# A change to a kernel

A Trainium2 kernel in Tile for eight cores. Each change is traced through the code before it is run; then its result is given, and at the end why.

## The inputs

From the reference program:

~~~python
D_MODEL = 1024
BATCH = 1
SEQ = 256
DEPTH = 1
D_MIX = D_MODEL
ATTN_WIDTH = D_MIX // 2
HGRN_WIDTH = D_MIX - ATTN_WIDTH
ATTN_HEAD_DIM = 64
N_Q_HEADS = ATTN_WIDTH // ATTN_HEAD_DIM
N_KV_HEADS = 2
KV_WIDTH = N_KV_HEADS * ATTN_HEAD_DIM
WINDOW = 128
ATTN_BLOCK = 128
HGRN_HEAD_DIM = 128
N_HGRN_HEADS = HGRN_WIDTH // HGRN_HEAD_DIM
HGRN_CHUNK = 64
N_EXPERTS = 32
TOP_K = 4
D_EXPERT = D_MODEL
SWIGLU_LIMIT = 7.0
SWIGLU_ALPHA = 1.702
LN_EPS = 1e-5
RMS_EPS = 1e-6
DEEPNORM_ALPHA = (2.0 * DEPTH) ** 0.25
DEEPNORM_BETA = (8.0 * DEPTH) ** -0.25
IN_WIDTHS = (ATTN_WIDTH, KV_WIDTH, KV_WIDTH, HGRN_WIDTH, HGRN_WIDTH, HGRN_WIDTH, HGRN_WIDTH, HGRN_WIDTH)
IN_COLS = sum(IN_WIDTHS)
IN_SPLITS = tuple(int(c) for c in np.cumsum(IN_WIDTHS)[:-1])
kernel_name = 'hymba_swa_hgrn2_moe_encoder'
_drawn_inputs = setup_float32
def setup_float32(seed: int = 0) -> dict:
    key = jax.random.key(0)
    ks = jax.random.split(key, 20)
    f32 = jnp.float32
    nrm = lambda k, shape, sc: jax.random.normal(k, shape, f32) * sc
    col_scale = jnp.concatenate([
        jnp.full((w,), sc, f32) for w, sc in zip(
            IN_WIDTHS, (1.0, 1.0, DEEPNORM_BETA, 1.0, DEEPNORM_BETA, 1.0, 1.0, 1.0))])
    return {
        'x': nrm(ks[0], (BATCH, SEQ, D_MODEL), 1.0),
        'emb_ln_g': 1.0 + nrm(ks[1], (D_MODEL,), 0.02),
        'emb_ln_b': nrm(ks[2], (D_MODEL,), 0.02),
        'w_in': nrm(ks[3], (DEPTH, D_MODEL, IN_COLS), D_MODEL ** -0.5) * col_scale,
        'attn_sink': nrm(ks[4], (DEPTH, N_Q_HEADS), 0.5),
        'hgrn_lb_logits': nrm(ks[5], (2, DEPTH + 1, HGRN_WIDTH), 0.1),
        'hgrn_norm_g': 1.0 + nrm(ks[6], (DEPTH, HGRN_WIDTH), 0.02),
        'w_out': nrm(ks[7], (DEPTH, D_MIX, D_MODEL), D_MIX ** -0.5 * DEEPNORM_BETA),
        'ln1_g': 1.0 + nrm(ks[8], (DEPTH, D_MODEL), 0.02),
        'ln1_b': nrm(ks[9], (DEPTH, D_MODEL), 0.02),
        'w_router': nrm(ks[10], (DEPTH, D_MODEL, N_EXPERTS), D_MODEL ** -0.5),
        'b_router': nrm(ks[11], (DEPTH, N_EXPERTS), 0.01),
        'w_up': nrm(ks[12], (DEPTH, N_EXPERTS, D_MODEL, 2 * D_EXPERT), D_MODEL ** -0.5),
        'b_up': nrm(ks[13], (DEPTH, N_EXPERTS, 2 * D_EXPERT), 0.01),
        'w_down': nrm(ks[14], (DEPTH, N_EXPERTS, D_EXPERT, D_MODEL), D_EXPERT ** -0.5 * DEEPNORM_BETA),
        'b_down': nrm(ks[15], (DEPTH, N_EXPERTS, D_MODEL), 0.01),
        'ln2_g': 1.0 + nrm(ks[16], (DEPTH, D_MODEL), 0.02),
        'ln2_b': nrm(ks[17], (DEPTH, D_MODEL), 0.02),
    }
def setup_float32(seed=0):
    import zlib
    import numpy as np
    out = dict(_drawn_inputs(seed))
    spreads = {}
    factors = {'attn_sink': 4.59,
     'hgrn_norm_g': 4.64,
     'b_router': 2.935,
     'b_up': 8.0,
     'b_down': 8.0,
     'ln2_g': 2.864,
     'ln2_b': 2.874}
    for name, (base, spread) in spreads.items():
        noise = np.random.default_rng([zlib.crc32(name.encode()), seed]).standard_normal(out[name].shape)
        drawn = base * np.exp(spread * noise) if base else spread * noise
        out[name] = __import__('jax').numpy.asarray(drawn.astype(out[name].dtype))
    for name, factor in factors.items():
        out[name] = (out[name] * factor).astype(out[name].dtype)
    return out
def setup_inputs():
    return {k: jnp.asarray(v).astype(jnp.bfloat16) for k, v in setup_float32(0).items()}
~~~

## The kernel

This version passes the check below. Lines that stand in the diff are not repeated here, as marked.

~~~python
from contextlib import ExitStack
import numpy as np
import concourse.bass as bass
from concourse import mybir
from concourse.kernels.custom_comms.mesh import (
    tile_mesh_allgather_device,
    tile_mesh_alltoall_device,
)
BF = mybir.dt.bfloat16
FH = mybir.dt.float16
F32 = mybir.dt.float32
ALU = mybir.AluOpType
ACT = mybir.ActivationFunctionType
AX = mybir.AxisListType
RG = [list(range(8))]
ALPHA = 2.0 ** 0.25
LN_EPS = 1e-5
RMS_EPS = 1e-6
CAP = 64
NBUF = 7
CORES = ("core_a", "core_b", "hbm")
def input_shard_spec():
    return {
        "w_up": (None, CORES, None, None),
        "b_up": (None, CORES, None),
        "w_down": (None, CORES, None, None),
        "b_down": (None, CORES, None),
    }
def _bf16(a):
    import ml_dtypes
    return np.ascontiguousarray(a).astype(ml_dtypes.bfloat16)
# ... lines 32 to 38 stand in the diff
    for i in range(2):
# ... lines 40 to 50 stand in the diff
    for k, v in parts.items():
        v = np.asarray(v, dtype=np.float32)
        offs[k] = (o, v.shape[1])
        cols.append(v)
        o += v.shape[1]
    return _bf16(np.concatenate(cols, 1)), offs
def kernel(tc, ins, outs):
    nc = tc.nc
    out = outs[0]
    pid = nc.sync.partition_id()
    head = pid // 2
    half = pid - head * 2
    cb_np, co = _const_bf16()
    p = np.arange(128)
    cf_np = np.concatenate(
        [np.eye(128), ((p[:, None] % 32) == (p[None, :] % 32)) / 1024.0], 1
    ).astype(np.float32)
    sl_np = np.array([[2.0 ** -(h + 1)] for h in range(8)], np.float32)
    cb_d = nc.inline_tensor(cb_np, name="k_cb")
    cf_d = nc.inline_tensor(cf_np, name="k_cf")
    sl_d = nc.inline_tensor(sl_np, name="k_sl")
    x = ins["x"][0]
    w_in = ins["w_in"][0].rearrange("(k p) f -> p k f", p=128)
    wu_d = ins["w_up"][0]
    wd_d = ins["w_down"][0]
# ... lines 76 to 91 stand in the diff
        for i in range(2):
            nc.sync.dma_start(out=xt[:, i], in_=x[128 * i:128 * i + 128, :])
        cb = cst.tile([128, cb_np.shape[1]], BF, name="cb")
        nc.scalar.dma_start(out=cb[:], in_=cb_d[:, :])
        cf = cst.tile([128, 256], F32, name="cf")
        nc.scalar.dma_start(out=cf[:], in_=cf_d[:, :])
        def C(name):
            o, n = co[name]
            return cb[:, o:o + n]
        ident = C("ident")
        identf = cf[:, 0:128]
        identh_t = cst.tile([128, 128], FH, name="identh")
# ... lines 104 to 161 stand in the diff
                us = [wts.tile([128, 8, 1024], BF, tag="w", name="wunit") for _ in range(2)]
                for k in range(8):
                    for e in range(2):
                        r0 = 128 * k
                        if part < 2:
                            src = wu_d[2 * q + e, r0:r0 + 128, 1024 * part:1024 * part + 1024]
                        else:
# ... lines 169 to 180 stand in the diff
        st = sb.tile([128, 2, 2, 6], F32, name="st")
        mv = sb.tile([128, 2, 2], F32, name="mv")
        ve = sb.tile([128, 2], F32, name="ve")
        rs0 = sb.tile([128, 2], F32, name="rs0")
        for i in range(2):
            for j in range(2):
                nc.vector.bn_stats(out=st[:, i, j], in_=xt[:, i, 512 * j:512 * j + 512])
            nc.vector.bn_aggr(out=mv[:, i], in_=st[:, i].rearrange("p a b -> p (a b)"))
            nc.vector.tensor_scalar_add(ve[:, i:i + 1], mv[:, i, 1:2], LN_EPS)
            nc.gpsimd.tensor_tensor(rs0[:, i:i + 1], ve[:, i:i + 1], nhalf[:, 0:1], ALU.pow)
# ... lines 191 to 220 stand in the diff
            t = mm([n, 256], F32, name=name)
# ... lines 222 to 238 stand in the diff
            for k in range(8):
                nc.tensor.matmul(
# ... lines 241 to 348 stand in the diff
        nc.vector.tensor_mul(cat[H], op[H], rr[H])
        sinkf = cst.tile([128, 1], F32, name="sinkf")
        nc.vector.tensor_copy(sinkf[:], sinkb[:])
        bias = sb.tile([128, 2, 256], F32, name="bias")
        nc.gpsimd.tensor_scalar(
            bias[:].rearrange("p a b -> p (a b)"), C("nd"), slope[:], None, ALU.mult
        )
        scp = mm([128, 2, 256], F32, name="scp")
        for i in range(2):
            nc.tensor.matmul(scp[:, i], qT[:, 128 * i:128 * i + 128], kT[:], start=True, stop=True)
        sc = sb.tile([128, 2, 256], F32, name="sc")
        nc.vector.tensor_add(sc[:], scp[:], bias[:])
        mx = sb.tile([128, 2], F32, name="mx")
        nc.vector.tensor_reduce(mx[:], sc[:], AX.X, ALU.max)
        nc.vector.tensor_scalar(mx[:], mx[:], sinkf[:], -1.0, ALU.max, ALU.mult)
        den = sb.tile([128, 2], F32, name="den")
        es = sb.tile([128, 2], F32, name="es")
        pe = sb.tile([128, 2, 256], F32, name="pe")
        pb = sb.tile([128, 2, 256], FH, name="pb")
        for i in range(2):
            nc.scalar.activation(pe[:, i], sc[:, i], ACT.Exp, bias=mx[:, i:i + 1], accum_out=den[:, i:i + 1])
        nc.scalar.activation(es[:], mx[:], ACT.Exp, bias=sinkf[:])
        nc.vector.tensor_add(den[:], den[:], es[:])
        nc.vector.reciprocal(den[:], den[:])
        for i in range(2):
            nc.vector.tensor_scalar_mul(pb[:, i], pe[:, i], den[:, i:i + 1])
        ptp = mm([128, 2, 256], FH, name="ptp")
        for j in range(2):
            for i in range(2):
                nc.tensor.transpose(ptp[:, j, 128 * i:128 * i + 128], pb[:, i, 128 * j:128 * j + 128], identh)
        pt = sb.tile([128, 2, 256], FH, name="pt")
        nc.scalar.copy(pt[:], ptp[:])
        aop = mm([64, 256], F32, name="aop")
# ... lines 382 to 396 stand in the diff
        part = f4.tile([128, 8, 256], FH, tag="f4", name="part")
        recv = f4.tile([128, 8, 256], FH, tag="f4", name="recv")
# ... lines 399 to 429 stand in the diff
                nc.tensor.matmul(sp[:], identh, src[:, R], start=R == 0, stop=R == 7)
            y = cst.tile([128, 256], F32, name=f"y{nm}")
            rs = cst.tile([128, 2], F32, name=f"rs{nm}")
            nc.vector.scalar_tensor_tensor(
                y[:], res[:], ALPHA, sp[:], ALU.mult, ALU.add, accum_out=rs[:, 0:1]
# ... lines 435 to 463 stand in the diff
        nc.vector.tensor_scalar_mul(nm[:], t8[:, 0:1], -1.0)
        ex = sb.tile([128, 32], F32, name="exg")
        nc.scalar.activation(ex[:], lg[:], ACT.Exp, bias=nm[:])
        gsum = sb.tile([128, 1], F32, name="gsum")
        nc.vector.scalar_tensor_tensor(ex[:], lg[:], t8[:, 3:4], ex[:], ALU.is_ge, ALU.mult, accum_out=gsum[:])
        nc.vector.reciprocal(gsum[:], gsum[:])
        gates = sb.tile([128, 8, 4], F32, name="gates")
        nc.vector.tensor_scalar_mul(gates[:].rearrange("p a b -> p (a b)"), ex[:], gsum[:])
        grec = cst.tile([128, 8, 4], F32, name="grec")
        tile_mesh_alltoall_device(tc, grec[:], gates[:], replica_groups=RG, stream="c")
        front.close()
        sb = stack.enter_context(tc.sbuf_pool(name="moe", bufs=1, reuse_waits="tile"))
        scr = stack.enter_context(tc.sbuf_pool(name="mscr", bufs=2, reuse_waits="tile"))
        mk = sb.tile([128, 8, 4], BF, name="mk")
        nc.vector.tensor_single_scalar(mk[:], grec[:], 0.0, ALU.is_gt)
        rkp = mm([128, 8, 4], F32, name="rkp")
        nc.tensor.matmul(rkp[:], C("lrank"), mk[:], start=True, stop=False, skip_group_check=True)
        for s in range(1, 8):
            nc.tensor.matmul(
                rkp[:, s:8], C("gones"), mk[:, 0:8 - s], start=False, stop=s == 7, skip_group_check=True
            )
        rk = sb.tile([128, 32], BF, name="rk")
        nc.vector.scalar_tensor_tensor(
            rk[:], rkp[:].rearrange("p a b -> p (a b)"), 1.0, mk[:].rearrange("p a b -> p (a b)"), ALU.add, ALU.mult
        )
        P = sb.tile([128, 8, 4 * CAP], FH, name="P")
        for R in range(8):
            nc.vector.tensor_tensor(
                P[:, R].rearrange("p (e s) -> p e s", e=4),
                rk[:, 4 * R:4 * R + 4].unsqueeze(2).to_broadcast([128, 4, CAP]),
# ... lines 494 to 506 stand in the diff
        evac(XT, xtp)
        PG = sb.tile([128, 8, 4 * CAP], FH, name="PG")
        for R in range(8):
            nc.gpsimd.tensor_mul(
                PG[:, R].rearrange("p (e s) -> p e s", e=4),
                P[:, R].rearrange("p (e s) -> p e s", e=4),
                grec[:, R].unsqueeze(2).to_broadcast([128, 4, CAP]),
            )
        scp_ = [mm([128, 8, 32], FH, name="scps") for _ in range(2)]
        SC = sb.tile([128, 2, 8, 32], FH, name="SC")
        for q in range(2):
            for R in range(8):
                nc.tensor.transpose(
                    scp_[q][:, R], PG[0:32, R, 128 * q:128 * q + 128], identh[0:32, 0:32], tile_position=(0, 0)
                )
            nc.vector.tensor_copy(SC[:, q], scp_[q][:])
        acc = None
        for q in range(2):
            a_all = sb.tile([128, 1024], FH, name=f"act{q}")
            for hf in range(2):
                u = units[q, hf]
                ups = [mm([128, 512], F32, name="ups") for _ in range(2)]
                for k in range(8):
                    for j in range(2):
                        for e in range(2):
                            nc.tensor.matmul(
                                ups[j][64 * e:64 * e + 64, :], XT[:, k, (2 * q + e) * 64:(2 * q + e) * 64 + 64],
                                u[e][:, k, 512 * j:512 * j + 512], start=k == 0, stop=False,
                                tile_position=(0, 64 * e), skip_group_check=True,
                            )
                for j in range(2):
# ... lines 538 to 545 stand in the diff
                    nc.vector.tensor_scalar_min(gl[:], ups[j][:, 0:512:2], 7.0)
                    sg = scr.tile([128, 256], F32, tag="sg", name="sg")
                    nc.scalar.activation(sg[:], gl[:], ACT.Sigmoid, scale=1.702)
                    li = scr.tile([128, 256], F32, tag="li", name="li")
                    nc.vector.tensor_scalar(li[:], ups[j][:, 1:512:2], 7.0, -7.0, ALU.min, ALU.max)
                    nc.vector.scalar_tensor_tensor(li[:], li[:], 1.0, gl[:], ALU.add, ALU.mult)
                    c0 = 512 * hf + 256 * j
                    nc.vector.tensor_mul(a_all[:, c0:c0 + 256], li[:], sg[:])
            aT = sb.tile([128, 8, 128], FH, name=f"aT{q}")
            for kk in range(2):
                tp = mm([128, 4, 128], FH, name="atp2")
                for k in range(4):
                    c0 = 128 * (4 * kk + k)
                    nc.tensor.transpose(tp[:, k], a_all[:, c0:c0 + 128], identh)
                nc.scalar.copy(aT[:, 4 * kk:4 * kk + 4], tp[:])
            wd = units[q, 2]
            yps = [mm([128, 512], F32, name="yps") for _ in range(2)]
# ... lines 563 to 570 stand in the diff
                    for e in range(2):
                        nc.tensor.matmul(
                            yps[j][64 * e:64 * e + 64, :], aT[:, k, 64 * e:64 * e + 64],
                            wd[e][:, k, 512 * j:512 * j + 512], start=False, stop=k == 7,
                            tile_position=(0, 64 * e), skip_group_check=True,
                        )
            Y = sb.tile([128, 1024], FH, name=f"Y{q}")
# ... lines 578 to 588 stand in the diff
        recv2 = sb.tile([128, 8, 256], FH, name="recv2")
# ... lines 590 to 598 stand in the diff
        for g in range(4):
            eng = nc.sync if g % 2 == 0 else nc.scalar
            eng.dma_start(out=ov[g], in_=fin[32 * g:32 * g + 32])
~~~

## The check

Each version is built for the chip and then run in the instruction-level simulator with its race detector on. The run must end, and the outputs must be finite and agree with the reference within bounds. A version can fail by a data race, a semaphore race, a deadlock, NaN or inf, wrong values, a read of memory that it has not written, or a refusal by the build. The simulator fills memory that was never written with NaN and refuses most reads of bytes that still belong to an earlier tile. Tile gives a tile its slot at its first write; tiles of one tag take their slots in the order in which the code first writes them, while other ready work may be reordered; a deadlock over slots is found when the kernel is built.

## Change 1, to the kernel above

~~~diff
--- before.py
+++ after.py
@@ -32,7 +32,6 @@
 def _const_bf16():
     p = np.arange(128)
     same_g = (p[:, None] // 32) == (p[None, :] // 32)
-    chunk = (p[:, None] // 64) == (p[None, :] // 64)
     parts = {}
     parts["ident"] = np.eye(128)
     nd = np.zeros((128, 2, 256))
@@ -40,11 +39,15 @@
         dist = np.abs(np.arange(256)[None, :] - (p[:, None] + 128 * i))
         nd[:, i] = np.where(dist <= 128, -dist, -1e30)
     parts["nd"] = nd.reshape(128, 512)
-    parts["atf"] = chunk & (p[:, None] <= p[None, :])
-    parts["atb"] = chunk & (p[:, None] >= p[None, :])
+    tri = np.concatenate([p[:, None] <= p[None, :]] * 2 + [np.ones((128, 128), bool)], 1)
+    parts["atf"] = tri
+    parts["atb"] = np.concatenate([p[:, None] >= p[None, :]] * 2 + [np.ones((128, 128), bool)], 1)
+    parts["sel"] = p[:, None] == (p[None, :] // 32)
+    parts["bsel"] = p[:, None] == (np.arange(256)[None, :] // 64)
+    parts["ones"] = np.ones((128, 64))
     parts["lrank"] = same_g & (p[:, None] < p[None, :])
     parts["gones"] = same_g
-    parts["scan"] = np.broadcast_to(np.arange(256)[None, :] % 64 != 0, (128, 256))
+    parts["scan"] = np.broadcast_to(np.arange(512)[None, :] % 64 != 0, (128, 512))
     parts["iota"] = np.broadcast_to(np.arange(1, CAP + 1)[None, :], (128, CAP))
     parts["mean"] = np.full((128, 128), 1.0 / 128)
     offs, cols, o = {}, [], 0
@@ -76,16 +79,14 @@
     with (
         tc.sbuf_pool(name="cst", bufs=1) as cst,
         tc.sbuf_pool(name="wts", bufs=NBUF) as wts,
-        tc.psum_pool(name="pbig", bufs=1) as pbig,
+        tc.psum_pool(name="pbig", bufs=4) as pbig,
         tc.psum_pool(name="pmm", bufs=4) as pmm,
         ExitStack() as stack,
     ):
         front = stack.enter_context(ExitStack())
         sb = front.enter_context(tc.sbuf_pool(name="front", bufs=1))
-        scr = front.enter_context(tc.sbuf_pool(name="fscr", bufs=16))
+        scr = front.enter_context(tc.sbuf_pool(name="fscr", bufs=3))
         f4 = front.enter_context(tc.sbuf_pool(name="f4", bufs=3))
-        def tmp(name, dtype=F32):
-            return scr.tile([128, 256], dtype, tag="t", name=name)
         def mm(shape, dtype=F32, tag="mm", name="mm"):
             return pmm.tile(shape, dtype, tag=tag, name=name)
         xt = f4.tile([128, 2, 1024], BF, tag="f4", name="xt")
@@ -104,58 +105,53 @@
         nc.vector.tensor_copy(identh_t[:], ident)
         identh = identh_t[:]
         gmean = cf[:, 128:256]
-        vrow = sb.tile([32, 128], BF, name="vrow")
-        nc.vector.memset(vrow[:], 0.0)
-        nc.scalar.dma_start(out=vrow[0:8, :], in_=ins["emb_ln_g"][:].rearrange("(k p) -> k p", p=128))
-        nc.scalar.dma_start(out=vrow[8:16, :], in_=ins["emb_ln_b"][:].rearrange("(k p) -> k p", p=128))
+        vecs = ("emb_ln_g", "emb_ln_b", "ln1_g", "ln1_b", "ln2_g", "ln2_b")
+        V = sb.tile([4, 6, 256], BF, name="V")
+        for n, nm_ in enumerate(vecs):
+            v_ = ins[nm_][:] if n < 2 else ins[nm_][0]
+            nc.scalar.dma_start(out=V[:, n], in_=v_.rearrange("(g c) -> g c", g=4))
         win = sb.tile([128, 8, 768], BF, name="win")
         def ld(dst, width, src):
             nc.sync.dma_start(out=win[:, :, dst:dst + width], in_=w_in[:, :, bass.ds(src, width)])
         kvh = pid // 4
-        ld(192, 128, 768 + head * 128)
         ld(320, 128, 1792 + head * 128)
         ld(448, 128, 2304 + head * 128)
+        lrow = sb.tile([4, 128], BF, name="lrow")
+        lbl = ins["hgrn_lb_logits"].rearrange("d l f -> (d l) f")
+        nc.sync.dma_start(out=lrow[:], in_=lbl[:, bass.ds(head * 128, 128)])
+        ld(192, 128, 768 + head * 128)
         ld(640, 64, 1280 + head * 128 + (1 - half) * 64)
         ld(704, 64, 1280 + pid * 64)
+        ld(576, 64, 640 + kvh * 64)
+        nrow = sb.tile([1, 128], BF, name="nrow")
+        nc.vector.memset(nrow[:], 0.0)
+        nc.sync.dma_start(out=nrow[:, 64:128], in_=ins["hgrn_norm_g"][:, bass.ds(pid * 64, 64)])
         ld(0, 64, pid * 64)
         ld(64, 64, 2816 + pid * 64)
         ld(128, 64, 512 + kvh * 64)
-        ld(576, 64, 640 + kvh * 64)
-        lbl = ins["hgrn_lb_logits"].rearrange("d l f -> (d l) f")
-        nc.sync.dma_start(out=vrow[16:20, :], in_=lbl[:, bass.ds(head * 128, 128)])
-        nc.sync.dma_start(out=vrow[20:21, 64:128], in_=ins["hgrn_norm_g"][:, bass.ds(pid * 64, 64)])
         sinkb = cst.tile([128, 1], BF, name="sinkb")
-        nc.sync.dma_start(out=sinkb[:], in_=ins["attn_sink"][0][bass.ds(pid, 1)].partition_broadcast(128))
         slope = cst.tile([128, 1], F32, name="slope")
-        nc.sync.dma_start(out=slope[:], in_=sl_d[bass.ds(pid, 1), 0].partition_broadcast(128))
         wo = sb.tile([128, 1024], BF, name="wo")
-        nc.sync.dma_start(out=wo[0:64, :], in_=ins["w_out"][0][bass.ds(pid * 64, 64), :])
-        nc.sync.dma_start(out=wo[64:128, :], in_=ins["w_out"][0][bass.ds(512 + pid * 64, 64), :])
         xo = sb.tile([128, 256], BF, name="xo")
-        for g in range(4):
-            nc.sync.dma_start(out=xo[32 * g:32 * g + 32, :], in_=x[bass.ds(pid * 32, 32), 256 * g:256 * g + 256])
-        def gvec(name, src):
-            t = cst.tile([128, 256], BF, name=name)
+        wrb = sb.tile([128, 8, 32], BF, name="wrb")
+        brb = sb.tile([1, 32], BF, name="brb")
+        bup = cst.tile([4, 2048], BF, name="bup")
+        bdn = cst.tile([4, 1024], BF, name="bdn")
+        def late_loads():
+            gp = nc.gpsimd
+            gid = gp.partition_id()
+            gp.dma_start(out=slope[:], in_=sl_d[bass.ds(gid, 1), 0].partition_broadcast(128))
+            gp.dma_start(out=sinkb[:], in_=ins["attn_sink"][0][bass.ds(gid, 1)].partition_broadcast(128))
+            gp.dma_start(out=wo[0:64, :], in_=ins["w_out"][0][bass.ds(gid * 64, 64), :])
+            gp.dma_start(out=wo[64:128, :], in_=ins["w_out"][0][bass.ds(512 + gid * 64, 64), :])
             for g in range(4):
-                nc.scalar.dma_start(
-                    out=t[32 * g:32 * g + 32, :], in_=src[256 * g:256 * g + 256].partition_broadcast(32)
-                )
-            return t
-        g0 = gvec("g0", ins["emb_ln_g"][:])
-        b0 = gvec("b0", ins["emb_ln_b"][:])
-        g1 = gvec("g1", ins["ln1_g"][0])
-        b1 = gvec("b1", ins["ln1_b"][0])
-        g2 = gvec("g2", ins["ln2_g"][0])
-        b2 = gvec("b2", ins["ln2_b"][0])
-        wrb = sb.tile([128, 8, 32], BF, name="wrb")
-        nc.scalar.dma_start(out=wrb[:], in_=ins["w_router"][0].rearrange("(k p) e -> p k e", p=128))
-        brb = sb.tile([128, 32], BF, name="brb")
-        nc.scalar.dma_start(out=brb[:], in_=ins["b_router"][0].partition_broadcast(128))
-        bup = cst.tile([128, 2048], BF, name="bup")
-        bdn = cst.tile([128, 1024], BF, name="bdn")
-        for e in range(4):
-            nc.scalar.dma_start(out=bup[32 * e:32 * e + 1, :], in_=ins["b_up"][0][e:e + 1])
-            nc.scalar.dma_start(out=bdn[32 * e:32 * e + 1, :], in_=ins["b_down"][0][e:e + 1])
+                gp.dma_start(
+                    out=xo[32 * g:32 * g + 32, :], in_=x[bass.ds(gid * 32, 32), 256 * g:256 * g + 256]
+                )
+            gp.dma_start(out=wrb[:], in_=ins["w_router"][0].rearrange("(k p) e -> p k e", p=128))
+            gp.dma_start(out=brb[:], in_=ins["b_router"][:, :])
+            gp.dma_start(out=bup[:], in_=ins["b_up"][0])
+            gp.dma_start(out=bdn[:], in_=ins["b_down"][0])
         units = {}
         for q in range(2):
             for part in range(3):
@@ -169,12 +165,13 @@
                             src = wd_d[2 * q + e, r0:r0 + 128, :]
                         nc.sync.dma_start(out=us[e][:, k], in_=src)
                 units[q, part] = us
-        def brow(q, e):
-            return slice(32 * (2 * q + e), 32 * (2 * q + e) + 1)
+        def bsel(q, e):
+            o = co["bsel"][0] + 64 * (2 * q + e)
+            return cb[0:4, o:o + 64]
         nhalf = cst.tile([128, 2], F32, name="nhalf")
         nc.vector.memset(nhalf[:], -0.5)
-        ones_r = cst.tile([128, 64], BF, name="ones_r")
-        nc.vector.memset(ones_r[:], 1.0)
+        eps_ln = cst.tile([128, 1], F32, name="eps_ln")
+        nc.vector.memset(eps_ln[:], LN_EPS)
         eps_rms = cst.tile([128, 1], F32, name="eps_rms")
         nc.vector.memset(eps_rms[:], RMS_EPS)
         xh = f4.tile([128, 2, 1024], FH, tag="f4", name="xh")
@@ -191,30 +188,36 @@
             nc.vector.tensor_scalar(
                 xh[:, i], xt[:, i], mv[:, i, 0:1], rs0[:, i:i + 1], ALU.subtract, ALU.mult
             )
-        vps = mm([128, 32], BF)
-        nc.tensor.transpose(vps[:], vrow[:], ident[0:32, 0:32])
-        vc = sb.tile([128, 32], F32, name="vc")
-        nc.vector.tensor_copy(vc[:], vps[:])
+        vps = mm([128, 24], BF, name="vps")
+        for n in range(2):
+            for b in range(2):
+                nc.tensor.transpose(vps[:, 8 * n + 4 * b:8 * n + 4 * b + 4], V[:, n, 128 * b:128 * b + 128], ident[0:4, 0:4])
+        nc.tensor.transpose(vps[:, 16:20], lrow[:], ident[0:4, 0:4])
+        nc.tensor.transpose(vps[:, 20:21], nrow[:], ident[0:1, 0:1])
+        vc = sb.tile([128, 24], F32, name="vc")
+        nc.vector.tensor_copy(vc[:, 0:21], vps[:, 0:21])
+        def gcol(n, k):
+            c = 8 * n + 4 * (k % 2) + k // 2
+            return vc[:, c:c + 1]
+        late_loads()
         hT = f4.tile([128, 8, 256], FH, tag="f4", name="hT")
         for k in range(8):
             tp = mm([128, 256], FH)
             for i in range(2):
                 nc.tensor.transpose(tp[:, 128 * i:128 * i + 128], xh[:, i, 128 * k:128 * k + 128], identh)
-            if k % 2 == 0:
+            if k % 3 != 2:
                 nc.vector.tensor_scalar(
-                    hT[:, k], tp[:], vc[:, k:k + 1], vc[:, 8 + k:9 + k], ALU.mult, ALU.add
+                    hT[:, k], tp[:], gcol(0, k), gcol(1, k), ALU.mult, ALU.add
                 )
             else:
                 nc.scalar.activation(
-                    hT[:, k], tp[:], ACT.Identity, bias=vc[:, 8 + k:9 + k], scale=vc[:, k:k + 1]
+                    hT[:, k], tp[:], ACT.Identity, bias=gcol(1, k), scale=gcol(0, k)
                 )
         lbv = sb.tile([128, 2], F32, name="lbv")
         oml = sb.tile([128, 2], F32, name="oml")
         noml = sb.tile([128, 2], F32, name="noml")
         nc.vector.tensor_sub(lbv[:], vc[:, 17:20:2], vc[:, 16:20:2])
-        nc.scalar.activation(lbv[:], lbv[:], ACT.Exp)
-        nc.vector.tensor_scalar_add(lbv[:], lbv[:], 1.0)
-        nc.vector.reciprocal(lbv[:], lbv[:])
+        nc.scalar.activation(lbv[:], lbv[:], ACT.Sigmoid, scale=-1.0)
         nc.vector.tensor_scalar(oml[:], lbv[:], -1.0, 1.0, ALU.mult, ALU.add)
         nc.vector.tensor_scalar_mul(noml[:], oml[:], -1.0)
         def proj(lo, n, name):
@@ -222,17 +225,27 @@
             for k in range(8):
                 nc.tensor.matmul(t[:], win[:, k, lo:lo + n], hT[:, k], start=k == 0, stop=k == 7)
             return t
-        zs = []
+        zp = mm([128, 2, 256], F32, name="zp")
         for d in range(2):
-            zp = proj(320 + 128 * d, 128, "zp")
-            s = tmp(f"sig{d}")
-            nc.scalar.activation(s[:], zp[:], ACT.Exp, scale=-1.0)
-            nc.vector.tensor_scalar_add(s[:], s[:], 1.0)
-            nc.vector.reciprocal(s[:], s[:])
-            zs.append(s)
+            for k in range(8):
+                nc.tensor.matmul(
+                    zp[:, d], win[:, k, 320 + 128 * d:448 + 128 * d], hT[:, k], start=k == 0, stop=k == 7
+                )
+        sg2 = sb.tile([128, 2, 256], F32, name="sg2")
+        nc.scalar.activation(sg2[:], zp[:], ACT.Sigmoid)
         qhp = proj(192, 128, "qhp")
-        qh = tmp("qh")
+        qh = sb.tile([128, 256], F32, name="qh")
         nc.vector.tensor_copy(qh[:], qhp[:])
+        qzp = proj(0, 128, "qzp")
+        qT = sb.tile([64, 256], FH, name="qT")
+        nc.vector.tensor_scalar_mul(qT[:], qzp[0:64, :], 0.125)
+        gs = sb.tile([128, 256], F32, name="gs")
+        H = slice(64, 128)
+        nc.scalar.activation(gs[H], qzp[H], ACT.Sigmoid)
+        nc.vector.scalar_tensor_tensor(gs[H], qzp[H], vc[H, 20:21], gs[H], ALU.mult, ALU.mult)
+        kp = proj(128, 64, "kp")
+        kT = sb.tile([64, 256], FH, name="kT")
+        nc.vector.tensor_copy(kT[:], kp[:])
         vi = sb.tile([128, 2, 192], FH, name="vi")
         for i in range(2):
             t = mm([128, 192], F32, name="vip")
@@ -241,108 +254,89 @@
                     t[:], hT[:, k, 128 * i:128 * i + 128], win[:, k, 576:768], start=k == 0, stop=k == 7
                 )
             nc.scalar.copy(vi[:, i], t[:])
-        qzp = proj(0, 128, "qzp")
-        qT = sb.tile([64, 256], FH, name="qT")
-        nc.vector.tensor_scalar_mul(qT[:], qzp[0:64, :], 0.125)
-        gs = tmp("gs")
-        zg = tmp("zg")
-        H = slice(64, 128)
-        nc.scalar.activation(gs[H], qzp[H], ACT.Exp, scale=-1.0)
-        nc.vector.tensor_scalar_mul(zg[H], qzp[H], vc[H, 20:21])
-        nc.vector.tensor_scalar_add(gs[H], gs[H], 1.0)
-        nc.vector.reciprocal(gs[H], gs[H])
-        nc.gpsimd.tensor_mul(gs[H], gs[H], zg[H])
-        kp = proj(128, 64, "kp")
-        kT = sb.tile([64, 256], FH, name="kT")
-        nc.scalar.copy(kT[:], kp[:])
         cat = sb.tile([128, 256], FH, name="cat")
-        dirs = []
+        pre = nc.scalar.preload_act_table_set("natural_log_exp_and_others")
+        lf = sb.tile([128, 2, 256], F32, name="lf")
+        kf = sb.tile([128, 2, 256], F32, name="kf")
         for d in range(2):
-            s = zs[d]
-            lf = tmp(f"lf{d}")
-            nc.scalar.activation(lf[:], s[:], ACT.Ln, bias=lbv[:, d:d + 1], scale=oml[:, d:d + 1])
-            kf = tmp(f"kf{d}")
-            nc.vector.tensor_scalar(kf[:], s[:], 1.0, noml[:, d:d + 1], ALU.subtract, ALU.mult)
-            cum = tmp(f"cum{d}")
-            nc.vector.tensor_tensor_scan(cum[:], C("scan"), lf[:], 0.0, ALU.mult, ALU.add)
-            c3 = cum[:].rearrange("p (n c) -> p n c", c=64)
-            if d == 0:
-                ref, last = c3[:, :, 32:33], c3[:, :, 63:64]
-            else:
-                cb2 = tmp("cumb")
-                b3 = cb2[:].rearrange("p (n c) -> p n c", c=64)
-                nc.vector.tensor_sub(b3, c3[:, :, 63:64].to_broadcast([128, 4, 64]), c3)
-                nc.vector.tensor_add(cb2[:], cb2[:], lf[:])
-                cum, c3 = cb2, b3
-                ref, last = c3[:, :, 31:32], c3[:, :, 0:1]
-            d1 = tmp(f"d1{d}")
-            d4 = tmp(f"d4{d}")
-            nc.vector.tensor_sub(d1[:].rearrange("p (n c) -> p n c", c=64), c3, ref.to_broadcast([128, 4, 64]))
-            nc.vector.tensor_sub(d4[:].rearrange("p (n c) -> p n c", c=64), last.to_broadcast([128, 4, 64]), c3)
-            dec = sb.tile([128, 4], F32, name=f"dec{d}")
-            nc.scalar.activation(dec[:].unsqueeze(2), last, ACT.Exp)
-            res = {}
-            for nm, src, sc, other in (
-                ("qr", d1, 1.0, qh), ("kr", d1, -1.0, kf), ("kd", d4, 1.0, kf), ("qi", cum, 1.0, qh),
-            ):
-                e = tmp("ex")
-                nc.scalar.activation(e[:], src[:], ACT.Exp, scale=sc)
-                o = sb.tile([128, 256], F32 if nm in ("qr", "kr") else FH, name=f"{nm}{d}")
-                nc.vector.tensor_mul(o[:], other[:], e[:])
-                res[nm] = o
-            at = sb.tile([128, 2, 128], FH, name=f"at{d}")
+            nc.scalar.activation(lf[:, d], sg2[:, d], ACT.Ln, bias=lbv[:, d:d + 1], scale=oml[:, d:d + 1])
+            nc.gpsimd.tensor_scalar(kf[:, d], sg2[:, d], 1.0, noml[:, d:d + 1], ALU.subtract, ALU.mult)
+        cum = sb.tile([128, 2, 256], F32, name="cum")
+        d1 = sb.tile([128, 2, 256], F32, name="d1")
+        d4 = sb.tile([128, 2, 256], F32, name="d4")
+        def ch(t):
+            return t.rearrange("p (n c) -> p n c", c=64)
+        lasts = []
+        for d in range(2):
+            c3 = ch(cum[:, d])
+            nc.vector.tensor_tensor_scan(cum[:, d], C("scan")[:, 0:256], lf[:, d], 0.0, ALU.mult, ALU.add)
+            if d == 1:
+                tot = sb.tile([128, 4, 1], F32, name="tot")
+                nc.vector.tensor_copy(tot[:], c3[:, :, 63:64])
+                nc.vector.tensor_sub(c3, tot[:].to_broadcast([128, 4, 64]), c3)
+                nc.vector.tensor_add(cum[:, d], cum[:, d], lf[:, d])
+            ref, last = (c3[:, :, 32:33], c3[:, :, 63:64]) if d == 0 else (c3[:, :, 31:32], c3[:, :, 0:1])
+            lasts.append(last)
+            nc.vector.tensor_sub(ch(d1[:, d]), c3, ref.to_broadcast([128, 4, 64]))
+            nc.gpsimd.tensor_sub(ch(d4[:, d]), last.to_broadcast([128, 4, 64]), c3)
+        def expo(src, sc, nm_):
+            e = scr.tile([128, 2, 256], F32, tag="ex", name="ex")
+            nc.scalar.activation(e[:], src[:], ACT.Exp, scale=sc)
+            return e
+        qb = qh[:].unsqueeze(1).to_broadcast([128, 2, 256])
+        qr = sb.tile([128, 2, 256], F32, name="qr")
+        kr = sb.tile([128, 2, 256], F32, name="kr")
+        kd = sb.tile([128, 2, 256], FH, name="kd")
+        qi = sb.tile([128, 2, 256], FH, name="qi")
+        e = expo(d1, -1.0, "kr")
+        nc.vector.tensor_mul(kr[:], kf[:], e[:])
+        e = expo(d1, 1.0, "qr")
+        nc.vector.tensor_mul(qr[:], qb, e[:])
+        e = expo(cum, 1.0, "qi")
+        nc.vector.tensor_mul(qi[:], qb, e[:])
+        dec = sb.tile([128, 2, 4], F32, name="dec")
+        for d in range(2):
+            nc.scalar.activation(dec[:, d].unsqueeze(2), lasts[d], ACT.Exp)
+        e = expo(d4, 1.0, "kd")
+        nc.vector.tensor_mul(kd[:], kf[:], e[:])
+        ats = []
+        for d in range(2):
+            o1, o2, o3, o4 = [64 * n for n in ((0, 1, 2, 3) if d == 0 else (3, 2, 1, 0))]
+            kk2 = sb.tile([128, 3, 64], FH, name=f"kk2{d}")
+            dn = (1, 2) if d == 0 else (2, 1)
+            nc.vector.tensor_scalar_mul(kk2[:, 0], kd[:, d, o1:o1 + 64], dec[:, d, dn[0]:dn[0] + 1])
+            nc.vector.tensor_scalar_mul(kk2[:, 1], kk2[:, 0], dec[:, d, dn[1]:dn[1] + 1])
+            nc.vector.tensor_scalar_mul(kk2[:, 2], kd[:, d, o2:o2 + 64], dec[:, d, dn[1]:dn[1] + 1])
+            ap_ = mm([128, 384], F32, name="atp")
+            r1, r2 = (0, 64) if d == 0 else (64, 0)
+            def blk(row, col, lhsT, tcol):
+                nc.tensor.matmul(
+                    ap_[row:row + 64, col:col + 64], lhsT, qi[:, d, tcol:tcol + 64], start=True, stop=True,
+                    tile_position=(0, row), skip_group_check=True,
+                )
             for j in range(2):
-                ap_ = mm([128, 128], F32, name="atp")
                 sl = slice(128 * j, 128 * j + 128)
-                nc.tensor.matmul(ap_[:], res["kr"][:, sl], res["qr"][:, sl], start=True, stop=True)
-                nc.vector.tensor_mul(at[:, j], ap_[:], C("atf" if d == 0 else "atb"))
-            kdp = mm([128, 2, 128], FH, name="kdp")
-            kdt = sb.tile([128, 2, 128], FH, name=f"kdt{d}")
-            for j in range(2):
-                nc.tensor.transpose(kdp[:, j], res["kd"][:, 128 * j:128 * j + 128], identh)
-            nc.scalar.copy(kdt[:], kdp[:])
-            order = [0, 1, 2, 3] if d == 0 else [3, 2, 1, 0]
-            kvps = [mm([128, 2, 128], F32, name="kvp") for _ in range(2)]
-            kvp = {}
-            for a in range(3):
-                n = order[a]
-                j, r = n // 2, 64 * (n % 2)
-                kvp[a] = kvps[n % 2][:, j]
-                nc.tensor.matmul(
-                    kvp[a], kdt[r:r + 64, j], vi[r:r + 64, j, 64:192], start=True, stop=True,
-                    tile_position=(r, 0),
-                )
-            sts = []
-            prev = sb.tile([128, 3, 128], F32, name=f"sf{d}")
-            nc.vector.tensor_copy(prev[:, 0], kvp[0])
-            for a in (1, 2):
-                nc.vector.scalar_tensor_tensor(
-                    prev[:, a], prev[:, a - 1], dec[:, order[a]:order[a] + 1], kvp[a], ALU.mult, ALU.add
-                )
-            sbf = sb.tile([128, 3, 128], FH, name=f"sbf{d}")
-            nc.scalar.copy(sbf[:], prev[:])
-            dirs.append((at, sbf, res["qi"], order))
+                nc.tensor.matmul(ap_[:, sl], kr[:, d, sl], qr[:, d, sl], start=True, stop=True, skip_group_check=True)
+            blk(r1, o2 % 128 + (0 if o2 < 128 else 128), kd[:, d, o1:o1 + 64], o2)
+            blk(r1, o4 % 128 + (0 if o4 < 128 else 128), kd[:, d, o3:o3 + 64], o4)
+            blk(r1, 256 + o3 % 128, kk2[:, 0], o3)
+            blk(r2, 256 + o3 % 128, kd[:, d, o2:o2 + 64], o3)
+            blk(r1, 256 + o4 % 128, kk2[:, 1], o4)
+            blk(r2, 256 + o4 % 128, kk2[:, 2], o4)
+            at = sb.tile([128, 384], FH, name=f"at{d}")
+            nc.vector.tensor_mul(at[:], ap_[:], C("atf" if d == 0 else "atb"))
+            ats.append(at)
         op = mm([128, 256], F32, name="op")
         for j in range(2):
             sl = slice(128 * j, 128 * j + 128)
-            nc.tensor.matmul(op[:, sl], vi[:, j, 64:192], dirs[0][0][:, j], start=True, stop=False, skip_group_check=True)
-            nc.tensor.matmul(op[:, sl], vi[:, j, 64:192], dirs[1][0][:, j], start=False, stop=False, skip_group_check=True)
-            todo = []
-            for at, sbf, qi, order in dirs:
-                for a in (1, 2, 3):
-                    n = order[a]
-                    if n // 2 == j:
-                        todo.append((sbf, a - 1, qi, n))
-            for idx, (sbf, a, qi, n) in enumerate(todo):
-                nc.tensor.matmul(
-                    op[:, 64 * n:64 * n + 64], sbf[:, a], qi[:, 64 * n:64 * n + 64], start=False,
-                    stop=idx == len(todo) - 1, skip_group_check=True,
-                )
+            src = [(j, ats[0], sl), (j, ats[1], sl), (1 - j, ats[0 if j == 1 else 1], slice(256, 384))]
+            for n, (jv, at, c_) in enumerate(src):
+                nc.tensor.matmul(op[:, sl], vi[:, jv, 64:192], at[:, c_], start=n == 0, stop=n == 2)
         sq = sb.tile([128, 256], BF, name="sq")
         nc.scalar.activation(sq[:], op[:], ACT.Square)
         ssp = mm([128, 256], F32, name="ssp")
         nc.tensor.matmul(ssp[:], C("mean"), sq[:], start=True, stop=True)
-        rr = tmp("rr")
+        rr = sb.tile([128, 256], F32, name="rr")
         nc.scalar.activation(rr[H], ssp[H], ACT.Ln, bias=eps_rms[H])
         nc.scalar.activation(rr[H], rr[H], ACT.Exp, scale=-0.5)
         nc.vector.tensor_mul(rr[H], rr[H], gs[H])
@@ -382,15 +376,17 @@
         for j in range(2):
             nc.tensor.matmul(aop[:], vi[:, j, 0:64], pt[:, j], start=j == 0, stop=j == 1)
         nc.scalar.copy(cat[0:64], aop[:])
+        def banks(nm_):
+            return [pbig.tile([128, 2, 256], F32, tag="big", name=nm_) for _ in range(4)]
         def scatter_to_owners(lhs_of, rhs_of, n, big):
             for S in range(8):
                 for a in range(n):
                     for g in range(4):
                         nc.tensor.matmul(
-                            big[32 * g:32 * g + 32, S], lhs_of(a, S), rhs_of(a, g),
+                            big[S // 2][32 * g:32 * g + 32, S % 2], lhs_of(a, S), rhs_of(a, g),
                             start=a == 0, stop=a == n - 1, tile_position=(0, 32 * g), skip_group_check=True,
                         )
-        big = pbig.tile([128, 8, 256], F32, tag="big", name="big")
+        big = banks("big")
         scatter_to_owners(
             lambda a, S: cat[:, 32 * S:32 * S + 32], lambda a, g: wo[:, 256 * g:256 * g + 256], 1, big
         )
@@ -399,31 +395,45 @@
         def evac(dst, src):
             for S in range(0, 8, 2):
                 if S % 4 == 0:
-                    nc.vector.tensor_copy(dst[:, S:S + 2], src[:, S:S + 2])
+                    nc.vector.tensor_copy(dst[:, S:S + 2], src[S // 2][:])
                 else:
-                    nc.scalar.copy(dst[:, S:S + 2], src[:, S:S + 2])
+                    nc.scalar.copy(dst[:, S:S + 2], src[S // 2][:])
         evac(part, big)
         tile_mesh_alltoall_device(tc, recv[:], part[:], replica_groups=RG, stream="a")
-        def group_ln(y, rs, g, b, nm):
-            junk = scr.tile([128, 256], F32, tag="t", name="junk")
+        gbc = cst.tile([128, 6, 256], BF, name="gbc")
+        for n in range(3):
+            gp_ = mm([128, 512], F32, name="gbp")
+            nc.tensor.matmul(
+                gp_[:], cb[0:4, co["sel"][0]:co["sel"][0] + 128],
+                V[:, 2 * n:2 * n + 2].rearrange("g a c -> g (a c)"), start=True, stop=True,
+            )
+            nc.scalar.copy(gbc[:, 2 * n:2 * n + 2].rearrange("p a c -> p (a c)"), gp_[:])
+        def group_ln(y, rs, n, nm, outs_, act_pow):
+            junk = scr.tile([128, 256], F32, tag="junk", name="junk")
             nc.scalar.activation(junk[:], y[:], ACT.Square, accum_out=rs[:, 1:2])
             mp = mm([128, 2], F32, name="mp")
             nc.tensor.matmul(mp[:], gmean, rs[:], start=True, stop=True)
             ms = cst.tile([128, 2], F32, name=f"ms{nm}")
             nc.vector.tensor_copy(ms[:], mp[:])
             v = cst.tile([128, 2], F32, name=f"v{nm}")
-            nc.vector.tensor_mul(v[:, 0:1], ms[:, 0:1], ms[:, 0:1])
-            nc.vector.scalar_tensor_tensor(v[:, 0:1], ms[:, 1:2], LN_EPS, v[:, 0:1], ALU.add, ALU.subtract)
-            nc.gpsimd.tensor_tensor(v[:, 1:2], v[:, 0:1], nhalf[:, 0:1], ALU.pow)
-            o = cst.tile([128, 256], F32, name=f"ln{nm}")
-            nc.vector.tensor_scalar(o[:], y[:], ms[:, 0:1], v[:, 1:2], ALU.subtract, ALU.mult)
-            nc.vector.tensor_mul(o[:], o[:], g[:])
-            nc.vector.tensor_add(o[:], o[:], b[:])
-            return o
-        xof = tmp("xof")
+            nc.vector.scalar_tensor_tensor(
+                v[:, 0:1], ms[:, 0:1], ms[:, 0:1], ms[:, 1:2], ALU.mult, ALU.subtract
+            )
+            if act_pow:
+                nc.scalar.activation(v[:, 0:1], v[:, 0:1], ACT.Ln, bias=eps_ln[:], scale=-1.0)
+                nc.scalar.activation(v[:, 1:2], v[:, 0:1], ACT.Exp, scale=-0.5)
+            else:
+                nc.vector.tensor_scalar(v[:, 0:1], v[:, 0:1], -1.0, LN_EPS, ALU.mult, ALU.add)
+                nc.gpsimd.tensor_tensor(v[:, 1:2], v[:, 0:1], nhalf[:, 0:1], ALU.pow)
+            o = scr.tile([128, 256], F32, tag="junk", name="lnw")
+            nc.vector.scalar_tensor_tensor(o[:], y[:], ms[:, 0:1], gbc[:, 2 * n], ALU.subtract, ALU.mult)
+            for t in outs_:
+                nc.vector.scalar_tensor_tensor(t[:], o[:], v[:, 1:2], gbc[:, 2 * n + 1], ALU.mult, ALU.add)
+        xof = sb.tile([128, 256], F32, name="xof")
         rso = sb.tile([128, 2], F32, name="rso")
         nc.vector.tensor_scalar(xof[:], xo[:], 1.0, 0.0, ALU.mult, ALU.add, accum_out=rso[:, 0:1])
-        ho = group_ln(xof, rso, g0, b0, "h")
+        ho = cst.tile([128, 256], F32, name="ho")
+        group_ln(xof, rso, 0, "h", [ho], True)
         def sum_recv(src, res, nm):
             sp = mm([128, 256], F32, name="sp")
             for R in range(8):
@@ -435,29 +445,32 @@
             )
             return y, rs
         y1, rs1 = sum_recv(recv, ho, "1")
-        h1 = group_ln(y1, rs1, g1, b1, "1")
-        h1b = sb.tile([128, 256], FH, name="h1b")
-        nc.scalar.copy(h1b[:], h1[:])
+        h1 = cst.tile([128, 256], F32, name="h1")
+        h1b = cst.tile([128, 256], FH, name="h1b")
+        group_ln(y1, rs1, 1, "1", [h1b, h1], True)
         hall = cst.tile([128, 8, 256], FH, name="hall")
         tile_mesh_allgather_device(tc, hall[:], h1b[:], "R p f -> S p R f", replica_groups=RG, stream="b")
         wrf = sb.tile([128, 8, 32], F32, name="wrf")
         nc.gpsimd.tensor_copy(wrf[:], wrb[:])
-        brf = sb.tile([128, 32], F32, name="brf")
-        nc.gpsimd.tensor_copy(brf[:], brb[:])
         htp = mm([128, 2, 128], F32, name="htp")
         for b in range(2):
             nc.tensor.transpose(htp[:, b], h1[:, 128 * b:128 * b + 128], identf)
         h1t = sb.tile([128, 2, 128], F32, name="h1t")
         nc.vector.tensor_copy(h1t[:], htp[:])
         lgp = mm([128, 32], F32, name="lgp")
+        for g in range(4):
+            nc.tensor.matmul(
+                lgp[32 * g:32 * g + 32, :], C("ones")[0:1, 0:32], brb[:], start=True, stop=False,
+                tile_position=(0, 32 * g), skip_group_check=True,
+            )
         for k in range(8):
             for g in range(4):
                 nc.tensor.matmul(
                     lgp[32 * g:32 * g + 32, :], h1t[:, k % 2, 32 * (k // 2):32 * (k // 2) + 32], wrf[:, k],
-                    start=k == 0, stop=k == 7, tile_position=(0, 32 * g), skip_group_check=True,
+                    start=False, stop=k == 7, tile_position=(0, 32 * g), skip_group_check=True,
                 )
         lg = sb.tile([128, 32], F32, name="lg")
-        nc.vector.tensor_add(lg[:], lgp[:], brf[:])
+        nc.vector.tensor_copy(lg[:], lgp[:])
         t8 = sb.tile([128, 8], F32, name="t8")
         nc.vector.max(t8[:], lg[:])
         nm = sb.tile([128, 1], F32, name="nm")
@@ -494,13 +507,13 @@
                 C("iota").unsqueeze(1).to_broadcast([128, 4, CAP]),
                 ALU.is_equal,
             )
-        xtp = pbig.tile([128, 8, 256], F32, tag="big", name="xtp")
+        xtp = banks("xtp")
         for b in range(2):
             for R in range(8):
                 for g in range(4):
                     r = slice(32 * g, 32 * g + 32)
                     nc.tensor.matmul(
-                        xtp[:, 2 * g + b], hall[r, R, 128 * b:128 * b + 128], P[r, R],
+                        xtp[g][:, b], hall[r, R, 128 * b:128 * b + 128], P[r, R],
                         start=R == 0, stop=R == 7, tile_position=(32 * g, 0), skip_group_check=True,
                     )
         XT = sb.tile([128, 8, 256], FH, name="XT")
@@ -538,8 +551,8 @@
                     for e in range(2):
                         c0 = 1024 * hf + 512 * j
                         nc.tensor.matmul(
-                            ups[j][64 * e:64 * e + 64, :], ones_r[brow(q, e)], bup[brow(q, e), c0:c0 + 512],
-                            start=False, stop=True, tile_position=(32 * (2 * q + e), 64 * e), skip_group_check=True,
+                            ups[j][64 * e:64 * e + 64, :], bsel(q, e), bup[:, c0:c0 + 512],
+                            start=False, stop=True, tile_position=(0, 64 * e), skip_group_check=True,
                         )
                 for j in range(2):
                     gl = scr.tile([128, 256], F32, tag="gl", name="gl")
@@ -563,8 +576,8 @@
             for j in range(2):
                 for e in range(2):
                     nc.tensor.matmul(
-                        yps[j][64 * e:64 * e + 64, :], ones_r[brow(q, e)], bdn[brow(q, e), 512 * j:512 * j + 512],
-                        start=True, stop=False, tile_position=(32 * (2 * q + e), 64 * e), skip_group_check=True,
+                        yps[j][64 * e:64 * e + 64, :], bsel(q, e), bdn[:, 512 * j:512 * j + 512],
+                        start=True, stop=False, tile_position=(0, 64 * e), skip_group_check=True,
                     )
             for k in range(8):
                 for j in range(2):
@@ -578,11 +591,11 @@
             nc.vector.tensor_copy(Y[:, 0:512], yps[0][:])
             nc.scalar.copy(Y[:, 512:1024], yps[1][:])
             if q == 0:
-                acc = pbig.tile([128, 8, 256], F32, tag="big", name="acc")
+                acc = banks("acc")
             for S in range(8):
                 for g in range(4):
                     nc.tensor.matmul(
-                        acc[32 * g:32 * g + 32, S], SC[:, q, S], Y[:, 256 * g:256 * g + 256],
+                        acc[S // 2][32 * g:32 * g + 32, S % 2], SC[:, q, S], Y[:, 256 * g:256 * g + 256],
                         start=q == 0 and S % 2 == 0, stop=q == 1, tile_position=(0, 32 * g), skip_group_check=True,
                     )
         part2 = sb.tile([128, 8, 256], FH, name="part2")
@@ -590,9 +603,8 @@
         evac(part2, acc)
         tile_mesh_alltoall_device(tc, recv2[:], part2[:], replica_groups=RG, stream="d")
         y2, rs2 = sum_recv(recv2, h1, "2")
-        h2 = group_ln(y2, rs2, g2, b2, "2")
         h2b = sb.tile([128, 256], BF, name="h2b")
-        nc.vector.tensor_copy(h2b[:], h2[:])
+        group_ln(y2, rs2, 2, "2", [h2b], False)
         fin = sb.tile([128, 8, 256], BF, name="fin")
         tile_mesh_allgather_device(tc, fin[:], h2b[:], "R p f -> S p R f", replica_groups=RG, stream="e")
         ov = out[0].rearrange("(R t) (g c) -> g t R c", t=32, g=4)
~~~

### Trace

**1. The hunks in order.**
- Constants: `atf`/`atb` become 384 wide, `scan` 512; `sel`, `bsel`, `ones` are new; `chunk` goes.
- Pools: `pbig` goes from 1 to 4 buffers, `fscr` from 16 to 3; `tmp` (tag "t") goes.
- Loads: `V` [4,6,256], `lrow`, `nrow` replace `vrow`; six `gvec` tiles go; `brb`, `bup`, `bdn` shrink in partitions; `late_loads` moves loads to the GpSimd queue.
- `bsel` replaces `brow`; `eps_ln` is new.
- `vps`/`vc` are 24 wide with `gcol`; sigmoid replaces exp plus reciprocal.
- HGRN: two-direction tiles `sg2`, `lf`, `kf`, `cum`, `d1`, `d4`, `qr`, `kr`, `kd`, `qi`; cross-chunk terms move into `ap_` [128,384].
- `banks` gives four one-bank tiles for `big`, `xtp`, `acc`.
- `gbc` by matmul; `group_ln` rewritten; router bias by matmul; expert bias through `bsel`.

**2. Constants.** `bsel(q, e)` takes columns from 64·(2q+e), rows 0:4. For q=1, e=1 that is columns 192..255, one only in row 3. `bup` row 3 is expert 3. `sel` sends row p//32 to partition p, matching "(g c) -> g c". Both right.

**3. `vc` columns.** Feature 128k+p lies in row g=k//2, half b=k%2. `c = 8 * n + 4 * (k % 2) + k // 2`: k=0 gives 0, k=3 gives 5, k=7 gives 7, each matching the write at `8 * n + 4 * b`. Could `vps[:, 20:21]` spoil a neighbour? The Trainium skill's PSUM page says that a 2-byte transpose writes whole words, an odd last element paired with zero. That zeroes column 21, and only `vps[:, 0:21]` is read. Nothing is lost.

**4. First writes.** `nrow` is memset before its DMA to 64:128. `lrow` and `V` are filled whole. `late_loads()` stands before every reader of `slope`, `sinkb`, `wo`, `xo`, `wrb`, `brb`, `bup`, `bdn`. `brb` [1,32] takes `ins["b_router"][:, :]`, shape [1,32]. Every read has a writer.

**5. Cross-chunk blocks, d=0.** o1..o4 = 0,64,128,192. Intra products fill columns 0:256. `blk(r1, o2 % 128 + ...)` overwrites rows 0:64 at column 64, and o4 gives column 192. The last four fill rows 0:64 and 64:128 at columns 256 and 320, so all 384 columns are written. `kk2[:, 0]` carries chunk 0 through `dec` 1, `kk2[:, 1]` also through 2, `kk2[:, 2]` carries chunk 1 through 2.

For d=1, o1..o4 = 192,128,64,0 with r1=64: blocks at columns 128 and 0, then 320 (o3) and 256 (o4), with `dn` = (2,1). Keys 192.. sit in rows 64:128 of half 1. Does start=True over finished blocks lose data? It clears bits, and every such matmul is a complete group.

**6. `op`.** For j=1 the third source is `vi[:, 0]` with `ats[0]` columns 256:384; for j=0 it is `vi[:, 1]` with `ats[1]`. Both are the right direction. Group j=0 is finished before j=1 starts in the same bank.

**7. Banks.** `pbig` 4 plus `pmm` 4 is 8 banks of 2 KiB. `acc[S // 2]` starts at S even and clears the bank's quadrants; S odd overwrites on clear bits; q=1 adds. In `xtp[g]` each row tile 32g has its own bank. `evac` reads `src[S // 2][:]`, which matches.

**8. Layer norm.** v = mean² − E[y²] = −var; `scale=-1.0, bias=eps_ln` gives ln(var+eps), and exp(−0.5·) gives rstd. The other path negates and adds LN_EPS before `pow`. Output is (y−mean)·g·rstd + b. After `front.close()`, `scr` names the "mscr" pool with two buffers; the final call makes two "junk" tiles.

**9. Router bias.** Each quadrant gets start=True with `ones` and `brb`, then start=False for all k. The bias is added once.

**10. SBUF space.** Does the front phase fit? Sixteen 1 KiB slots go, but many 2 KiB single-buffer tiles arrive. The Trainium skill's SBUF page gives about 208 KiB usable per partition, 212992 B. Bytes per partition, small tiles rounded to 32:
- `wts`: 7 × 16384 = 114688. `f4`: 3 × 4096 = 12288.
- `fscr`: "ex" 3 × 2048 and "junk" 3 × 1024 = 9216.
- `cst`: `cb` has 128+512+384+384+128+256+64+128+128+512+64+128 = 2816 columns, 5632 B; `cf` 1024, `identh` 256, `bup`+`bdn` 6144, `gbc` 3072, `hall` 4096, `ho`+`h1` 2048, `h1b` 512, `y1`+`y2` 2048, `grec` 128, small ones 448. Sum 25408.
- `front`, loads: `V` 3072, `win` 12288, `lrow`+`nrow` 512, `wo` 2048, `xo` 512, `wrb` 512, `brb` 64; statistics and columns 384. Sum 19392.
- `front`, projections: `sg2` 2048, `qh` 1024, `qT`+`kT` 1024, `gs` 1024, `vi` 768, `cat` 512. Sum 6400, running 25792.
- `front`, HGRN: `lf`, `kf`, `cum`, `d1`, `d4`, `qr`, `kr` 14336; `kd`+`qi` 2048; `kk2` 768; `at` 1536; `tot`+`dec` 64; `sq` 512; `rr` 1024. Sum 20288, running 46080.
- `front`, attention and router: `bias`, `sc`, `pe` 6144; `pb`+`pt` 2048; `mx`, `den`, `es` 96; `xof` 1024; `rso` 32; `wrf`+`h1t` 2048; gate tiles 480. Sum 11872, running 57952.

Total: 114688 + 12288 + 9216 + 25408 + 57952 = 219552 B, 6560 B over the limit.

**11. Cross-check on the passing code.** `cst` 23584 (`cb` 3200, six gains 3072, three `ln` tiles 3072), `fscr` 16384, `front` 43264 (with `sf`, `sbf`, `kdt` and per-direction `qr`, `kr`), `f4` and `wts` as before: 210208 B. That lies under about 208 KiB by about 2,600 B. The same counting thus accepts the earlier version and rejects this one. `fscr` gives back 7168 B, while `front` gains 14688 and `cst` 1824. `NBUF` is unchanged at 7.

**12. Could slots be shared?** Each tile of `front` has its own name and hence its own tag, with `bufs=1`, so `lf` and `pe` hold separate slots. `front` closes only after `gates` is exchanged, so the MoE pools do not overlap it.

**13. Weighing.** The arithmetic, banks and first writes close. The front phase's space total does not: about 214.4 KiB against about 208 KiB, met at build before any instruction runs. The remaining doubt is the exact limit, since 224 KiB is physically active, and how the pools are packed. The forecast is a refusal by the build for lack of SBUF space.

Verdict before the run: the build refuses it (chance of passing: 36 in 100).

### Result

The version was refused by the build.

~~~text
ValueError: Not enough space for pool "f4" with 12 kb per partition, max_allocated=0 in MemoryType.SB. There was 5.4375 kb per partition left
Pool allocated at kernel.py:103
~~~

## Trying a fix

Step 10 already found this fault. Pool "f4" wants 12 KiB and 5.4375 is left, so 6720 B are missing, close to the 6560 counted there. Four 2048 B tiles of `front` can take the slots of earlier tiles that are dead by then, keeping all buffers and prefetch.

~~~diff
--- before.py
+++ after.py
@@ -232,5 +232,5 @@
                     zp[:, d], win[:, k, 320 + 128 * d:448 + 128 * d], hT[:, k], start=k == 0, stop=k == 7
                 )
-        sg2 = sb.tile([128, 2, 256], F32, name="sg2")
+        sg2 = sb.tile([128, 2, 256], F32, tag="sgqr", name="sg2")
         nc.scalar.activation(sg2[:], zp[:], ACT.Sigmoid)
         qhp = proj(192, 128, "qhp")
@@ -257,11 +257,11 @@
         cat = sb.tile([128, 256], FH, name="cat")
         pre = nc.scalar.preload_act_table_set("natural_log_exp_and_others")
-        lf = sb.tile([128, 2, 256], F32, name="lf")
-        kf = sb.tile([128, 2, 256], F32, name="kf")
+        lf = sb.tile([128, 2, 256], F32, tag="lfbias", name="lf")
+        kf = sb.tile([128, 2, 256], F32, tag="kfsc", name="kf")
         for d in range(2):
             nc.scalar.activation(lf[:, d], sg2[:, d], ACT.Ln, bias=lbv[:, d:d + 1], scale=oml[:, d:d + 1])
             nc.gpsimd.tensor_scalar(kf[:, d], sg2[:, d], 1.0, noml[:, d:d + 1], ALU.subtract, ALU.mult)
         cum = sb.tile([128, 2, 256], F32, name="cum")
-        d1 = sb.tile([128, 2, 256], F32, name="d1")
+        d1 = sb.tile([128, 2, 256], F32, tag="d1pe", name="d1")
         d4 = sb.tile([128, 2, 256], F32, name="d4")
         def ch(t):
@@ -285,5 +285,5 @@
             return e
         qb = qh[:].unsqueeze(1).to_broadcast([128, 2, 256])
-        qr = sb.tile([128, 2, 256], F32, name="qr")
+        qr = sb.tile([128, 2, 256], F32, tag="sgqr", name="qr")
         kr = sb.tile([128, 2, 256], F32, name="kr")
         kd = sb.tile([128, 2, 256], FH, name="kd")
@@ -344,5 +344,5 @@
         sinkf = cst.tile([128, 1], F32, name="sinkf")
         nc.vector.tensor_copy(sinkf[:], sinkb[:])
-        bias = sb.tile([128, 2, 256], F32, name="bias")
+        bias = sb.tile([128, 2, 256], F32, tag="lfbias", name="bias")
         nc.gpsimd.tensor_scalar(
             bias[:].rearrange("p a b -> p (a b)"), C("nd"), slope[:], None, ALU.mult
@@ -351,5 +351,5 @@
         for i in range(2):
             nc.tensor.matmul(scp[:, i], qT[:, 128 * i:128 * i + 128], kT[:], start=True, stop=True)
-        sc = sb.tile([128, 2, 256], F32, name="sc")
+        sc = sb.tile([128, 2, 256], F32, tag="kfsc", name="sc")
         nc.vector.tensor_add(sc[:], scp[:], bias[:])
         mx = sb.tile([128, 2], F32, name="mx")
@@ -358,5 +358,5 @@
         den = sb.tile([128, 2], F32, name="den")
         es = sb.tile([128, 2], F32, name="es")
-        pe = sb.tile([128, 2, 256], F32, name="pe")
+        pe = sb.tile([128, 2, 256], F32, tag="d1pe", name="pe")
         pb = sb.tile([128, 2, 256], FH, name="pb")
         for i in range(2):
~~~

Four shared slots free 8192 B against 6720 missing, which leaves 1472 B. In each pair every use of the first tile stands before the first write of the second: `sg2` then `qr`, `lf` then `bias`, `kf` then `sc`, `d1` then `pe`. All slot waits therefore point backwards and close no cycle. The main risk is a second fault that the build stop hid, in the new one-column transpose, the activation table preload or the overwritten blocks. Chance of passing: 77 in 100.

The patched version passed the check.

The run confirms that four shared slots are room enough and that their waits close no cycle; the patched version was not run on a chip. The patch cures the fault. It gives up some overlap: `bias` needs only `C("nd")` and `slope`, yet now waits for the last use of `lf`, and `sc` waits for that of `kf`. The unread half of `scan`, 512 B, could go too, but alone would not suffice. No pair was tested alone.

## Why change 1 failed

A pool is refused when its slots exceed what the pools opened before it have left, so the pool in the message need not be the one that grew. In `front`, `bufs=1` keeps a slot for each tag, by default the tile's name, until the pool closes, even when the tile is dead. Before the change the scan tiles rotated through tag "t", whose sixteen slots were reused as their tiles died; that kept the total within bounds.

On a chip. The build refuses this version, so no program exists and nothing reaches a chip.

The trace in hindsight. The forecast was right. Step 10 decided it, with step 11's count of the passing code and step 12's separate slots. Recounted, 25408, 57952, 219552 and 210208 all hold. The trace's excess is 160 B short of the message's, and no printed line explains those 160 B. The result settles step 13's doubt about "the exact limit": the build refuses well below 224 KiB. Steps 2 to 9 could not be tested in the refused version; the patched version keeps the lines they trace, apart from slot tags, and passed the check.

To carry over. When a change adds or widens tiles, or gives tiles tags of their own, add up the SBUF pools that are open at one time: for each tag, its largest tile in bytes per partition times `bufs`. Compare the sum with the usable space; the count of a version that passes checks the method. A larger sum than before is no fault while it fits, and the pool named in the refusal may be unchanged.
